# A change to a kernel

A Trainium2 kernel in Tile for eight cores. Each change is traced through the code before it is run; then its result is given, and at the end why.

## The inputs

From the reference program:

~~~python
D_MODEL = 2048
BATCH = 1
SEQ = 256
DEPTH = 1
DN_HEAD_DIM = 128
DN_HEADS = (D_MODEL // 2) // DN_HEAD_DIM
DN_WIDTH = DN_HEADS * DN_HEAD_DIM
CONV_WIDTH = 4
CHUNK = 64
POOL_WINDOWS = (2, 4, 8, 16)
POOL_GROUPS = len(POOL_WINDOWS)
POOL_WIDTH = D_MODEL - DN_WIDTH
POOL_GROUP_DIM = POOL_WIDTH // POOL_GROUPS
MIX_WIDTH = DN_WIDTH + POOL_WIDTH
IN_COLS = 4 * DN_WIDTH + 2 * DN_HEADS + POOL_WIDTH
N_EXPERTS = 16
N_GROUPS = 4
EXPERTS_PER_GROUP = N_EXPERTS // N_GROUPS
TOP_K = 2
D_EXPERT = 1024
DISPATCH_BLOCK = 128
PLE_DIM = 256
ALPHA = (2.0 * DEPTH) ** 0.25
BETA_INIT = (8.0 * DEPTH) ** -0.25
LN_EPS = 1e-5
RMS_EPS = 1e-6
kernel_name = "hybrid_deltanet_pool_groupmoe_deepnorm"
_drawn_inputs = setup_float32
def setup_float32(seed: int = 0) -> dict:
    key = jax.random.key(0)
    ks = jax.random.split(key, 24)
    f32 = jnp.float32
    nrm = lambda k, shape: jax.random.normal(k, shape, f32)
    dt = jnp.exp(jax.random.uniform(ks[5], (DEPTH, DN_HEADS), f32, math.log(1e-3), math.log(1e-1)))
    return {
        "x": nrm(ks[0], (BATCH, SEQ, D_MODEL)),
        "p": nrm(ks[1], (DEPTH, BATCH, SEQ, PLE_DIM)),
        "w_in": nrm(ks[2], (DEPTH, D_MODEL, IN_COLS)) * D_MODEL ** -0.5,
        "conv_w": nrm(ks[3], (DEPTH, CONV_WIDTH, 3 * DN_WIDTH)) * CONV_WIDTH ** -0.5,
        "a_log": jnp.log(jax.random.uniform(ks[4], (DEPTH, DN_HEADS), f32, 1.0, 16.0)),
        "dt_bias": dt + jnp.log(-jnp.expm1(-dt)),
        "dn_norm_w": 1.0 + 0.02 * nrm(ks[6], (DEPTH, DN_HEAD_DIM)),
        "pool_w": nrm(ks[7], (DEPTH, POOL_GROUPS, POOL_GROUP_DIM, POOL_GROUP_DIM)) * POOL_GROUP_DIM ** -0.5,
        "pool_scale": 1.0 + 0.1 * nrm(ks[8], (DEPTH, POOL_WIDTH)),
        "w_out": nrm(ks[9], (DEPTH, MIX_WIDTH, D_MODEL)) * (MIX_WIDTH ** -0.5 * BETA_INIT),
        "ln1_g": 1.0 + 0.02 * nrm(ks[10], (DEPTH, D_MODEL)),
        "ln1_b": 0.02 * nrm(ks[11], (DEPTH, D_MODEL)),
        "w_router": nrm(ks[12], (D_MODEL, N_EXPERTS)) * D_MODEL ** -0.5,
        "b_router": 0.01 * nrm(ks[13], (N_EXPERTS,)),
        "w_e_gate": nrm(ks[14], (DEPTH, N_EXPERTS, D_MODEL, D_EXPERT)) * D_MODEL ** -0.5,
        "w_e_up": nrm(ks[15], (DEPTH, N_EXPERTS, D_MODEL, D_EXPERT)) * D_MODEL ** -0.5,
        "w_e_down": nrm(ks[16], (DEPTH, N_EXPERTS, D_EXPERT, D_MODEL)) * (D_EXPERT ** -0.5 * BETA_INIT),
        "ln2_g": 1.0 + 0.02 * nrm(ks[17], (DEPTH, D_MODEL)),
        "ln2_b": 0.02 * nrm(ks[18], (DEPTH, D_MODEL)),
        "w_ple_proj": nrm(ks[19], (DEPTH, PLE_DIM, D_MODEL)) * (PLE_DIM ** -0.5 * BETA_INIT),
        "w_ple_gate": nrm(ks[20], (DEPTH, D_MODEL, D_MODEL)) * D_MODEL ** -0.5,
    }
def setup_float32(seed=0):
    import zlib
    import numpy as np
    out = dict(_drawn_inputs(seed))
    spreads = {}
    factors = {'dn_norm_w': 3.555, 'ln2_g': 2.948, 'ln2_b': 2.963}
    for name, (base, spread) in spreads.items():
        noise = np.random.default_rng([zlib.crc32(name.encode()), seed]).standard_normal(out[name].shape)
        drawn = base * np.exp(spread * noise) if base else spread * noise
        out[name] = __import__('jax').numpy.asarray(drawn.astype(out[name].dtype))
    for name, factor in factors.items():
        out[name] = (out[name] * factor).astype(out[name].dtype)
    return out
def setup_inputs():
    return {k: jnp.asarray(v).astype(jnp.bfloat16) for k, v in setup_float32(0).items()}
~~~

## The kernel

This version passes the check below. Parts that the changes do not touch are left out, as marked.

~~~python
import math
import ml_dtypes
import numpy as np
import concourse.bass as bass
import concourse.tile as tile
from concourse import mybir
from concourse.kernels.custom_comms.mesh import tile_mesh_allgather_device
BF = mybir.dt.bfloat16
F32 = mybir.dt.float32
F16 = mybir.dt.float16
I32 = mybir.dt.int32
ALU = mybir.AluOpType
ACT = mybir.ActivationFunctionType
AX = mybir.AxisListType
GROUP = [list(range(8))]
ALPHA = 2.0 ** 0.25
CORES = ("core_a", "core_b", "hbm")
WIN = 64
RING = 14
DEPTH = 4
DBG = None
def input_shard_spec():
# ... lines 23 to 46 left out
    cb = np.concatenate(blocks, 1).astype(ml_dtypes.bfloat16)
# ... lines 48 to 55 left out
def kernel(tc, ins, outs):
# ... lines 57 to 61 left out
    SYNC = mybir.DependencyInfo(mybir.DependencyClass.Sync, mybir.DependencyReason.DATA)
    chain = []
    def wload(o, i):
        ins_ = nc.sync.dma_start(out=o, in_=i)
        if len(chain) >= DEPTH:
            tc.add_manual_dep(ins_.ins, chain[-DEPTH].ins.name, SYNC, reason="limit queued loads")
        chain.append(ins_)
        return ins_
    def dbg(name, ap):
        if DBG is not None:
            DBG(nc, name, ap)
    V, S, G, T = nc.vector, nc.scalar, nc.gpsimd, nc.tensor
    streams = iter(range(100))
    def allgather(o, i, pat):
        tile_mesh_allgather_device(tc, o, i, pat, replica_groups=GROUP, stream=next(streams))
# ... lines 77 to 79 left out
    with cpool_cm as cp, wpool_cm as wp, ppool_cm as pp:
        psb = [pp.tile([128, 2, 256], F32, name=f"psb{i}") for i in range(4)]
        turn = [0]
        def bank():
            turn[0] += 1
            return psb[turn[0] % 4]
        def psum(name, shape=(128, 512), dt=F32):
            v = bank()[:].rearrange("p a b -> p (a b)")
            if dt != F32:
                v = v.bitcast(dt)
            v = v[0:shape[0], 0:math.prod(shape[1:])]
            names = "abcd"[:len(shape) - 1]
            if len(names) > 1:
                v = v.rearrange(f"p ({' '.join(names)}) -> p {' '.join(names)}", **dict(zip(names, shape[1:])))
            return v
        def ctile(shape, dt, name, tag=None):
            return cp.tile(list(shape), dt, name=name, tag=tag or name)
        apool_cm = tc.sbuf_pool(name="pa", bufs=1)
        with apool_cm as ap_:
            def at(shape, dt, name, tag=None, bufs=1):
                return ap_.tile(list(shape), dt, name=name, tag=tag or name, bufs=bufs)
            ms_cm = tc.manual_schedule(engines={mybir.EngineType.PE})
            ms_cm.__enter__()
            wz = ctile([128, 512], BF, "wz")
# ... lines 104 to 107 left out
            cb = ctile([128, 8, 128], BF, "cb")
# ... lines 109 to 117 left out
            def load_head(t):
                for q in range(2):
                    wload(wq4[t][:, 8 * q:8 * q + 8], w_in[:, 8 * q:8 * q + 8, bass.ds(pid * 128 + t * 1024, 128)])
# ... lines 121 to 150 left out
            identf = ctile([128, 128], F32, "identf")
# ... lines 152 to 161 left out
            V.memset(eps6[:, 2:3], 1e-5)
            gu_ps = []
            for i in range(4):
                t_ = pp.tile([128, 2, 256], F32, name=f"gu_ps{i}")
                gu_ps.append(t_)
            wos = [at([128, 8, 256], BF, f"wo{w}", tag=f"wq{w}") for w in range(2)]
            wov = ins["w_out"][0].rearrange("(w r p) c -> p w r c", w=2, p=128)
            wload(wos[1][:], wov[:, 1])
            wload(wos[0][:], wov[:, 0])
            xs_ = at([128, 2, 256], BF, "xs_")
            lnrows = at([8, 4, 256], BF, "lnrows")
            for k, nm in enumerate(("ln1_g", "ln1_b", "ln2_g", "ln2_b")):
                nc.gpsimd.dma_start(out=lnrows[:, k, :], in_=ins[nm][0].rearrange("(r c) -> r c", r=8))
            wr = at([128, 16, 16], BF, "wr")
            nc.gpsimd.dma_start(out=wr[:], in_=ins["w_router"].rearrange("(p j) e -> p j e", j=16))
            ln1p = at([128, 2, 16], BF, "ln1p")
            nc.gpsimd.dma_start(out=ln1p[:, 0], in_=ins["ln1_g"][0].rearrange("(p j) -> p j", j=16))
            nc.gpsimd.dma_start(out=ln1p[:, 1], in_=ins["ln1_b"][0].rearrange("(p j) -> p j", j=16))
            wrs = at([128, 2, 16], BF, "wrs")
            nc.gpsimd.dma_start(out=wrs[:], in_=ins["w_router"][bass.ds(pid * 256, 256), :].rearrange("(k p) e -> p k e", p=128))
            brb = at([128, 16], BF, "brb")
            nc.gpsimd.dma_start(out=brb[:], in_=ins["b_router"].rearrange("(a e) -> a e", a=1).to_broadcast([128, 16]))
            g1s = at([128, 2], BF, "g1s")
            nc.gpsimd.dma_start(out=g1s[:], in_=ins["ln1_g"][0, bass.ds(pid * 256, 256)].rearrange("(k p) -> p k", p=128))
            g2s = at([128, 2], BF, "g2s")
            nc.gpsimd.dma_start(out=g2s[:], in_=ins["ln2_g"][0, bass.ds(pid * 256, 256)].rearrange("(k p) -> p k", p=128))
            lnsl = ctile([128, 4, 256], BF, "lnsl")
            for k, nm in enumerate(("ln1_g", "ln1_b")):
                nc.gpsimd.dma_start(out=lnsl[:, k, :], in_=ins[nm][:, bass.ds(pid * 256, 256)].to_broadcast([128, 256]))
            guw = []
            def load_gu(e):
                t_ = wp.tile([128, 2, 16, 128], BF, name=f"guw{e}", tag="guw", bufs=RING)
                for k, nm in enumerate(("w_e_gate", "w_e_up")):
                    for q in range(2):
                        wload(t_[:, k, 8 * q:8 * q + 8].rearrange("p (j t) c -> p j t c", t=2),
                              ins[nm][0, e].rearrange("(j p t) c -> p j t c", j=8, t=2)[:, 4 * q:4 * q + 4])
                guw.append(t_)
            for e in range(RING):
                load_gu(e)
            def warm(n, bank=2):
                for i in range(n):
                    T.matmul(gu_ps[(bank + i) % 4 if n == 8 else bank][:].rearrange("p a b -> p (a b)"), lhsT=wz[:, 0:128], rhs=wz[:], start=True, stop=True)
            warm(8, 0)
            G.tensor_copy(out=xs_[:], in_=x[:, :, bass.ds(pid * 256, 256)])
            xT = at([128, 8, 2, 256], BF, "xT")
            for j in range(8):
                pt = psum("xt_ps", (128, 2, 2, 128), BF)
                for t in range(2):
                    for h in range(2):
                        T.transpose(pt[:, t, h, :], x[:, h, j * 256 + t * 128:j * 256 + (t + 1) * 128], ident)
                (V.tensor_copy if j % 2 == 0 else S.copy)(out=xT[:, j].rearrange("p t n -> p (t n)"), in_=pt[:].rearrange("p t h n -> p (t h n)"))
            pcw = psum("pcw", (128, 3, 4), BF)
            for t in range(3):
                T.transpose(pcw[:, t, :], cw4[:, t, :], ident[0:4, 0:4])
            cwT = at([128, 12], F32, "cwT")
            V.tensor_copy(out=cwT[:], in_=pcw[:].rearrange("p a b -> p (a b)"))
# ... lines 218 to 224 left out
            PJ = [gu_ps[3][:, 0], gu_ps[0][:, 0], gu_ps[1][:, 0], gu_ps[0][:, 1]]
            PU = [gu_ps[2][:, 0], gu_ps[3][:, 1]]
            def projmm(t, c):
                mm(PJ[t], wq4[t][:, c, :], xT[:, c // 2, c % 2, :], c == 0, c == 15)
            def sigmoid(i, nm, shape=(128, 256)):
                s_ = at(list(shape), F32, nm)
                S.activation(out=s_[:], in_=i, func=ACT.Exp, scale=-1.0)
                S.activation(out=s_[:], in_=s_[:], func=ACT.Ln, bias=1.0)
                S.activation(out=s_[:], in_=s_[:], func=ACT.Exp, scale=-1.0)
                return s_
            CV = {}
            def conv(t):
                y = at([128, 256], F32, f"cv{t}")
                S.mul(out=y[:], in_=PJ[t], mul=cwT[:, 4 * t + 3:4 * t + 4])
                for d in (1, 2, 3):
                    V.scalar_tensor_tensor(out=y[:, d:256], in0=PJ[t][:, 0:256 - d], scalar=cwT[:, 4 * t + 3 - d:4 * t + 4 - d], in1=y[:, d:256], op0=ALU.mult, op1=ALU.add)
                CV[t] = (y, sigmoid(y[:], f"sg{t}"))
            def l2a(t):
                conv(t)
                y, sg = CV[t]
                V.tensor_mul(out=y[:], in0=y[:], in1=sg[:])
                sq = at([128, 256], BF, f"sq{t}")
                V.tensor_mul(out=sq[:], in0=y[:], in1=y[:])
                CV[t] = (y, sg, sq)
            def l2b(t, o):
                y, sg, sq = CV[t]
                pss = psum("pss", (128, 256))
                mm(pss[:], ones_b[:], sq[:], True, True)
                S.activation(out=sg[:], in_=pss[:], func=ACT.Ln, bias=eps6[:, 0:1])
                if t == 0:
                    S.activation(out=sg[:], in_=sg[:], func=ACT.Exp, scale=-0.5, bias=eps6[:, 1:2])
                else:
                    S.activation(out=sg[:], in_=sg[:], func=ACT.Exp, scale=-0.5)
                V.tensor_mul(out=o, in0=y[:], in1=sg[:])
# ... lines 259 to 270 left out
            F = []
            def fill(n):
                for _ in range(min(n, len(F))):
                    F.pop(0)()
            def f_v():
                conv(2)
                V.tensor_mul(out=vT[:], in0=CV[2][0][:], in1=CV[2][1][:])
            def f_q():
                l2b(0, qT)
                V.tensor_mul(out=qd1[:], in0=qT[:, 128:256], in1=egB[:])
            def f_aq():
                paq = psum("paq", (128, 2, 128))
                for h in range(2):
                    mm(paq[:, h], kT[:, h * 128:(h + 1) * 128], qT[:, h * 128:(h + 1) * 128], True, True)
                V.tensor_mul(out=aq[:], in0=paq[:], in1=dec[:])
            def umm(h, c):
                mm(PU[h], xT[:, c // 2, c % 2, h * 128:(h + 1) * 128], wu[:, c, :], c == 0, c == 15)
                if c == 15:
                    S.copy(out=u[:, h], in_=PU[h])
            def f_tk():
                ptk = psum("ptk", (128, 4, 128), F16)
                for h in range(2):
                    T.transpose(ptk[:, h], kT[:, h * 128:(h + 1) * 128], id16[:])
                    T.transpose(ptk[:, 2 + h], vT[:, h * 128:(h + 1) * 128], id16[:])
                V.tensor_scalar(out=kdec0[:], in0=ptk[:, 0], scalar1=dec[:, 0, 127:128], scalar2=None, op0=ALU.mult)
                V.tensor_copy(out=vt[:], in_=ptk[:, 2:4])
            def f_z():
                sgz = sigmoid(PJ[3], "sgz")
                V.scalar_tensor_tensor(out=zs[:], in0=PJ[3], scalar=nwf[:, 0:1], in1=sgz[:], op0=ALU.mult, op1=ALU.mult)
            def f_pd():
                pd = psum("pd", (128, 2, 256))
                for k in range(2):
                    mm(pd[:, k, :], u[:, 0, k * 128:(k + 1) * 128], mtab[:, 0, :], True, False)
                    mm(pd[:, k, 128:256], u[:, 1, k * 128:(k + 1) * 128], mtab[:, 1, 128:256], False, True)
                S.copy(out=dT[:], in_=pd[:])
            def f_yp():
                pyp = psum("pyp", (128, 256))
                for k in range(2):
                    mm(pyp[:], pw[:, k], dT[:, k], k == 0, k == 1)
                V.tensor_scalar(out=y1[:, 1], in0=pyp[:], scalar1=nwf[:, 1:2], scalar2=None, op0=ALU.mult)
                allgather(evp[:], y1[:, 1], "R p f -> S p R f")
            def later(f, *args):
                F.append(lambda: f(*args))
# ... lines 314 to 380 left out
            BT = at([128, 2, 128], BF, "BT")
            for h in range(2):
                V.scalar_tensor_tensor(out=BT[:, h], in0=pkk[:, h], scalar=beta[:, h:h + 1], in1=dec[:, h], op0=ALU.mult, op1=ALU.mult)
            def evac(h, o, i):
                if h == 0:
                    V.tensor_copy(out=o, in_=i)
                else:
                    S.copy(out=o, in_=i)
# ... lines 389 to 400 left out
            X, XT = [None, None], [None, None]
# ... lines 402 to 503 left out
            def mixT(w, ev, k):
                for R in range(8):
                    T.matmul(pmT[:, k], lhsT=wos[w][:, R, k * 128:(k + 1) * 128], rhs=ev[:, R, :], start=w == 1 and R == 0 and k == 0, stop=w == 0 and R == 7, skip_group_check=True)
            def mix(w, ev, h):
                for R in range(8):
                    T.matmul(pm[:, h], lhsT=ev[:, R, h * 128:(h + 1) * 128], rhs=wos[w][:, R, :], start=w == 1 and R == 0 and h == 0, stop=w == 0 and R == 7, skip_group_check=True)
# ... lines 510 to 548 left out
            e2done = V.tensor_copy(out=e2i[:], in_=pl[:])
            with tc.issue_after(e2done.ins):
                for h in range(2):
                    V.scalar_tensor_tensor(out=e2r[:, h], in0=xs_[:, h], scalar=ALPHA, in1=pm[:, h], op0=ALU.mult, op1=ALU.add)
                for h in range(2):
                    V.scalar_tensor_tensor(out=r32[:, h], in0=xs_[:, h], scalar=ALPHA, in1=pm[:, h], op0=ALU.mult, op1=ALU.add)
                um1 = ctile([128, 128], BF, "um1")
                V.tensor_scalar(out=um1[:], in0=ustrict, scalar1=-1.0, scalar2=None, op0=ALU.add)
            dbg("r32", r32[:])
            with tc.issue_after(e2done.ins):
                plg = psum("plg", (128, 2, 2, 8), BF)
                for k in range(2):
                    for t in range(2):
                        T.transpose(plg[:, k, t, :], lnrows[:, k, t::2], ident[0:8, 0:8])
                gb1 = ctile([128, 2, 2, 8], F32, "gb1")
                V.tensor_copy(out=gb1[:], in_=plg[:])
                pl2 = psum("pl2", (128, 2, 2, 8), BF)
                for m in range(2):
                    for k in range(2):
                        T.transpose(pl2[:, m, k, :], lnrows[:, 2 + m, k * 128:(k + 1) * 128], ident[0:8, 0:8])
                gb2 = ctile([128, 2, 8, 2], BF, "gb2")
                V.tensor_copy(out=gb2[:].rearrange("p k r m -> p m k r"), in_=pl2[:])
                g2f = ctile([128, 2], F32, "g2f")
                V.tensor_copy(out=g2f[:], in_=g2s[:])
                io = ctile([128, 512], F16, "io")
                G.iota(io[:], [[1, 512]], base=0, channel_multiplier=0, allow_small_or_imprecise_dtypes=True)
                tm = ctile([128, 2, 16], F32, "tm")
                ti = ctile([128, 32], F32, "ti")
                G.iota(ti[:], [[0, 2], [1, 16]], base=0, channel_multiplier=0, allow_small_or_imprecise_dtypes=True)
                tiv = ti[:].rearrange("p (h e) -> p h e", h=2)
                V.tensor_scalar(out=tm[:], in0=tiv, scalar1=-(2.0 ** -21), scalar2=1.0, op0=ALU.mult, op1=ALU.add)
                pat = ctile([128, 32], F32, "pat")
                V.tensor_scalar(out=pat[:], in0=ti[:], scalar1=0.5, scalar2=None, op0=ALU.is_gt)
            warm(10, 3)
        bpool_cm = tc.sbuf_pool(name="pb", bufs=1, reuse_waits="tile")
        dpool_cm = tc.sbuf_pool(name="pdn", bufs=1, reuse_waits="tile")
        with dpool_cm as dp:
          hall = dp.tile([128, 9, 512], BF, name="hall")
          hidT = dp.tile([128, 768], BF, name="hidT")
          CwT = dp.tile([128, 4, 256], BF, name="CwT")
          ax1 = dp.tile([128, 2, 256], F32, name="ax1")
          axT = dp.tile([128, 2, 256], F32, name="axT")
          with bpool_cm as bp:
            def bt(shape, dt, name):
                return bp.tile(list(shape), dt, name=name)
            evf = ctile([128, 8, 2, 18], F32, "evf")
            allgather(evf[:].rearrange("p r h f -> p r (h f)"), e2i[:].rearrange("p h f -> p (h f)"), "R p f -> S p R f")
            evb = ctile([128, 8, 2, 256], BF, "evb", "x8")
            allgather(evb[:].rearrange("p r h f -> p r (h f)"), e2r[:].rearrange("p h f -> p (h f)"), "R p f -> S p R f")
            sm = bt([128, 2, 18], F32, "sm")
# ... lines 599 to 676 left out
            P = bt([128, 2, 512], BF, "P")
# ... lines 678 to 694 left out
            def disp(i, h):
                R, t = i // 2, i % 2
                if h == 0:
                    pxgs[i] = psum("pxg")
                mm(pxgs[i][:], ns[h][R // 2][:, (R % 2) * 256 + t:(R % 2 + 1) * 256:2], P[:, h], h == 0, h == 1)
                if h == 0:
                    return
                if t == 0:
                    V.tensor_scalar(out=xgv[:, R, t, :], in0=pxgs[i][:], scalar1=gb1[:, 0, t, R:R + 1], scalar2=gb1[:, 1, t, R:R + 1], op0=ALU.mult, op1=ALU.add)
                else:
                    S.activation(out=xgv[:, R, t, :], in_=pxgs[i][:], func=ACT.Identity, scale=gb1[:, 0, t, R:R + 1], bias=gb1[:, 1, t, R:R + 1])
# ... lines 706 to 715 left out
            _, nn_pe = nc.values_load_multi_w_load_instructions(cnt[0:1, 2, 0:5], [mybir.EngineType.PE], min_val=0, max_val=256, skip_runtime_bounds_check_because="an expert has at most 256 tokens")
            _, st_v = nc.values_load_multi_w_load_instructions(cnt[0:1, 0, :], [mybir.EngineType.DVE], min_val=0, max_val=512, skip_runtime_bounds_check_because="an expert's first row is a sum of counts, at most 512")
            _, st_a = nc.values_load_multi_w_load_instructions(cnt[0:1, 0, :], [mybir.EngineType.Activation], min_val=0, max_val=512, skip_runtime_bounds_check_because="an expert's first row is a sum of counts, at most 512")
            gsem = tc.alloc_semaphore("gsem")
            xes = {}
            SECS = [(0, 2), (2, 4), (6, 4), (10, 4), (14, 2)]
            def window(i):
                e, m = SECS[i]
                xe = bp.tile([128, 4, 16, WIN], BF, name="xe", bufs=2)
                for q in range(m):
                    w_ = V.tensor_copy(out=xe[:, q], in_=xg[:, bass.ds(st_v[e + q], 8192)].rearrange("p (c n) -> p c n", n=512)[:, :, 0:WIN])
                    xes.setdefault("first", w_)
                xes[i] = xe
            window(0)
            firstx = xes["first"]
            with tc.issue_after(firstx.ins):
                V.memset(hall[:, 8, :], 0.0)
            for i, (e, m) in enumerate(SECS):
                for k in range(m):
                    if e + k >= RING:
                        load_gu(e + k)
                if i + 1 < len(SECS):
                    window(i + 1)
                xe = xes[i]
                gus = gu_ps[0:m] if i % 2 == 0 else [bank() for q in range(m)]
                with tc.tile_critical(done={(gsem, 1): [wz, *gus, *guw[e:e + m], xe, xg]}):
                    with T.If(nn_pe[i] > WIN):
                        def over(c, first, lastc):
                            for q in range(m):
                                for k in range(2):
                                    if c is None:
                                        l_, r_ = wz[:, 0:128], wz[:, 0:256 - WIN]
                                    else:
                                        l_ = guw[e + q][:, k].rearrange("p c n -> p (c n)")[:, bass.ds(c * 128, 128)]
                                        r_ = xg[:, bass.ds(st_pe[e + q] + c * 512 + WIN, 256 - WIN)]
                                    mm(gus[q][:, k, WIN:256], l_, r_, first, lastc)
                        over(None, True, False)
                        with T.Fori(0, 16) as c:
                            over(c, False, False)
                        over(None, False, True)
                    for q in range(m):
                        for k in range(2):
                            for c in range(16):
                                last = mm(gus[q][:, k, 0:WIN], guw[e + q][:, k, c, :], xe[:, q, c, :], c == 0, c == 15)
                    last.then_inc(gsem, 1)
                for q in range(m):
                    h1 = bp.tile([128, 256], F32, name="h1", bufs=2)
                    S.activation(out=h1[:], in_=gus[q][:, 0], func=ACT.Silu)
                    V.tensor_tensor(out=hidT[:, bass.ds(st_v[e + q], 256)], in0=h1[:], in1=gus[q][:, 1], op=ALU.mult)
            with tc.issue_after(firstx.ins):
                wsum = bt([128, 2], F32, "wsum")
                wk = bt([128, 2, 2], F32, "wk")
                for i, kk in enumerate((k1f, k2f)):
                    V.tensor_tensor(out=jk[:], in0=kk, in1=ex[:], op=ALU.mult)
                    V.tensor_reduce(out=wk[:, i], in_=jk[:], axis=AX.X, op=ALU.add)
                V.tensor_tensor(out=wsum[:], in0=wk[:, 0], in1=wk[:, 1], op=ALU.add)
                V.reciprocal(out=wsum[:], in_=wsum[:])
                V.tensor_tensor(out=wk[:], in0=wk[:], in1=wsum[:].unsqueeze(1).to_broadcast([128, 2, 2]), op=ALU.mult)
                wd_ = bt([128, 2], F32, "wd_")
                V.tensor_tensor(out=wd_[:], in0=wk[:, 0], in1=wk[:, 1], op=ALU.subtract)
                Pw = bt([128, 2, 512], BF, "Pw")
                for h in range(2):
# ... lines 778 to 783 left out
                for h in range(2):
# ... lines 785 to 788 left out
                    for k in range(2):
                        T.transpose(pxt[:, k], ax1[:, h, k * 128:(k + 1) * 128], identf[:])
                    V.tensor_copy(out=axT[:, :, h * 128:(h + 1) * 128], in_=pxt[:])
                for k in range(2):
                    V.tensor_scalar(out=axT[:, k], in0=axT[:, k], scalar1=g2f[:, k:k + 1], scalar2=None, op0=ALU.mult)
          epool_cm = tc.sbuf_pool(name="pe", bufs=1, reuse_waits="tile")
          with epool_cm as ep:
            def et(shape, dt, name):
                return ep.tile(list(shape), dt, name=name)
            wds = {}
            for e, m in [(i, 2) for i in range(0, 14, 2)] + [(14, 1), (15, 1)]:
                t_ = wp.tile([128, m, 8, 256], BF, name=f"wd{e}", tag="guw", bufs=RING)
                for k in range(m):
                    for q in range(2):
                        wload(t_[:, k, 4 * q:4 * q + 4], ins["w_e_down"][0, e + k].rearrange("(r p) c -> p r c", p=128)[:, 4 * q:4 * q + 4])
                    wds[e + k] = (t_, k)
            allgather(hall[:, 0:8, :], hidT[:, 0:512], "R p f -> S p R f")
            YT = [et([128, 768], BF, f"YT{k}") for k in range(2)]
            dsem = tc.alloc_semaphore("dsem")
            pb_ = et([128, 2, 256], BF, "pb_")
            wload(pb_[:], ins["p"][0, 0].rearrange("(h p) k -> p h k", p=128))
            wpp = et([128, 2, 256], BF, "wpp")
            wload(wpp[:], ins["w_ple_proj"][0].rearrange("(k p) c -> p k c", p=128))
            wg = wp.tile([128, 8, 2, 256], BF, name="wg", tag="guw", bufs=RING)
            wgv = ins["w_ple_gate"][0].rearrange("(r k p) c -> p r k c", r=8, k=2)
            wload(wg[:, 0:4], wgv[:, 0:4])
            wload(wg[:, 4:8], wgv[:, 4:8])
            for k, nm in enumerate(("ln2_g", "ln2_b")):
                wload(lnsl[:, 2 + k, :], ins[nm][:, bass.ds(pid * 256, 256)].to_broadcast([128, 256]))
            warm(20)
            ms_cm.__exit__(None, None, None)
            ms2 = tc.manual_schedule(engines={mybir.EngineType.PE, mybir.EngineType.DVE, mybir.EngineType.Activation})
            ms2.__enter__()
            mh = et([128, 2], F32, "mh")
            V.memset(mh[:, 0:1], -0.5)
            V.memset(mh[:, 1:2], 0.5)
            hes = []
            hf = hall[:].rearrange("p r n -> p (r n)")
            DSECS = [(0, 2, 0), (2, 4, 1), (6, 4, 2), (10, 2, 3), (12, 2, 3), (14, 1, 4), (15, 1, 4)]
            def hwin(i):
                if i >= len(DSECS):
                    return
                e, m, _ = DSECS[i]
                he = ep.tile([128, m, 8, WIN], BF, name=f"he{e}")
                for q in range(m):
                    V.tensor_copy(out=he[:, q], in_=hf[:, bass.ds(st_v[e + q], 4096)].rearrange("p (r n) -> p r n", n=512)[:, :, 0:WIN])
                hes.append(he)
            hwin(0)
            hwin(1)
            for i, (e, m, c_) in enumerate(DSECS):
                nb = (m + 1) // 2
                if i in (1, 3, 4):
                    bk = [bank() for _ in range(2 * nb)]
                elif i == 6:
                    bk = gu_ps[2:4]
                else:
                    bk = gu_ps[0:2 * nb]
                yv = lambda q, k: bk[k * nb + q // 2][:, q % 2]
                if i > 2:
                    for _ in range(2 if m > 1 else 1):
                        T.matmul(bk[0][:].rearrange("p a b -> p (a b)"), lhsT=wz[:, 0:128], rhs=wz[:], start=True, stop=True)
                hwin(i + 2)
                he = hes[i]
                wt = lambda q: wds[e + q][0][:, wds[e + q][1]]
                tl = list({id(wds[e + q][0]): wds[e + q][0] for q in range(m)}.values())
                with tc.tile_critical(done={(dsem, 1): [wz, *bk, *tl, he, hall]}):
                    with T.If(nn_pe[c_] > WIN):
                        def over2(c, first, lastc):
                            for q in range(m):
                                for k in range(2):
                                    if c is None:
                                        l_, r_ = wz[:, 0:128], wz[:, 0:256 - WIN]
                                    else:
                                        l_ = wt(q).rearrange("p r c -> p (r c)")[:, bass.ds(c * 256 + k * 128, 128)]
                                        r_ = hf[:, bass.ds(st_pe[e + q] + c * 512 + WIN, 256 - WIN)]
                                    mm(yv(q, k)[:, WIN:256], l_, r_, first, lastc)
                        over2(None, True, False)
                        with T.Fori(0, 8) as c:
                            over2(c, False, False)
                        over2(None, False, True)
                    for q in range(m):
                        for k in range(2):
                            for R in range(8):
                                last = mm(yv(q, k)[:, 0:WIN], wt(q)[:, R, k * 128:(k + 1) * 128], he[:, q, R, :], R == 0, R == 7)
                    last.then_inc(dsem, 1)
                for q in range(m):
                    V.tensor_copy(out=YT[0][:, bass.ds(st_v[e + q], 256)], in_=yv(q, 0))
                    S.copy(out=YT[1][:, bass.ds(st_a[e + q], 256)], in_=yv(q, 1))
            ppT = psum("ppT", (128, 2, 2, 128), BF)
            for h in range(2):
                for k in range(2):
                    T.transpose(ppT[:, k, h], pb_[:, h, k * 128:(k + 1) * 128], ident)
            pT = et([128, 2, 256], BF, "pT")
            S.copy(out=pT[:], in_=ppT[:].rearrange("p k h n -> p k (h n)"))
            Y = et([128, 4, 256], BF, "Y")
            for g in range(2):
                py_ = psum("py_", (128, 2, 2, 128), BF)
                for q in range(2):
                    for k in range(2):
                        T.transpose(py_[:, q, k], YT[k][:, (2 * g + q) * 128:(2 * g + q + 1) * 128], ident)
                (V.tensor_copy if g == 0 else S.copy)(out=Y[:, 2 * g:2 * g + 2], in_=py_[:].rearrange("p q k c -> p q (k c)"))
            r2 = et([128, 2, 256], F32, "r2")
            jk2 = et([128, 256], F32, "jk2")
            ev4 = []
            hp = et([128, 2, 256], F32, "hp")
            ppp = gu_ps[1]
            for h in range(2):
                for k in range(2):
                    mm(ppp[:, h], pT[:, k, h * 128:(h + 1) * 128], wpp[:, k], k == 0, k == 1)
            S.mul(out=hp[:], in_=ppp[:], mul=0.5)
            for h in range(2):
                hs = slice(h * 128, (h + 1) * 128)
                e4i = et([128, 130], F32, f"e4i{h}")
                e4b = e4i[:, 0:128].bitcast(BF)
                pr2 = psum("pr2", (128, 256))
                prt2 = psum("prt2", (128, 2, 128))
                for q in range(4):
                    mm(pr2[:], CwT[:, q, hs], Y[:, q], q == 0, q == 3)
                for k in range(2):
                    for q in range(4):
                        mm(prt2[:, k], Y[:, q, k * 128:(k + 1) * 128], CwT[:, q, hs], q == 0, q == 3)
                V.scalar_tensor_tensor(out=r2[:, h], in0=pr2[:], scalar=1.0, in1=ax1[:, h], op0=ALU.mult, op1=ALU.add, accum_out=e4i[:, 128:129])
                S.activation(out=jk2[:], in_=r2[:, h], func=ACT.Square, accum_out=e4i[:, 129:130])
                for k in range(2):
                    V.scalar_tensor_tensor(out=e4b[:, k * 128:(k + 1) * 128], in0=prt2[:, k], scalar=g2f[:, k:k + 1], in1=axT[:, k, hs], op0=ALU.mult, op1=ALU.add)
                ev = et([128, 8, 130], F32, f"ev4{h}")
                allgather(ev[:], e4i[:], "R p f -> S p R f")
                ev4.append(ev)
            dbg("r2", r2[:])
            ov = out[0].rearrange("(h p) (r c) -> p r h c", p=128, r=8)
            r2g = et([128, 2, 256], F32, "r2g")
            for h in range(2):
                V.tensor_tensor(out=r2g[:, h], in0=r2[:, h], in1=lnsl[:, 2], op=ALU.mult)
            hpb = et([128, 2, 256], F32, "hpb")
            for h in range(2):
                V.tensor_tensor(out=hpb[:, h], in0=hp[:, h], in1=lnsl[:, 3], op=ALU.add)
            pgw2 = psum("pgw2", (2, 256))
            for R in range(8):
                for k in range(2):
                    mm(pgw2[:], gb2[:, k, R, :], wg[:, R, k, :], R == 0 and k == 0, R == 7 and k == 1)
            gw = et([2, 256], F32, "gw")
            S.copy(out=gw[:], in_=pgw2[:])
            ms = [et([128, 2], F32, f"ms{h}") for h in range(2)]
            va2 = [et([128, 2], F32, f"va2{h}") for h in range(2)]
            rs2 = [et([128, 2], F32, f"rs2{h}") for h in range(2)]
            msT = [et([2, 128], F32, f"msT{h}") for h in range(2)]
            x2 = et([128, 2, 256], F32, "x2")
            lo = et([128, 2, 256], F32, "lo")
            pg = [psum("pg", (128, 256)) for h in range(2)]
            def stat(h):
                sm2 = et([128, 2], F32, f"sm2{h}")
                V.tensor_reduce(out=sm2[:], in_=ev4[h][:, :, 128:130].rearrange("p r f -> p f r"), axis=AX.X, op=ALU.add)
                V.tensor_scalar(out=ms[h][:, 0:1], in0=sm2[:, 0:1], scalar1=-1.0 / 2048, scalar2=None, op0=ALU.mult)
                V.tensor_scalar(out=va2[h][:, 0:1], in0=sm2[:, 1:2], scalar1=1.0 / 2048, scalar2=None, op0=ALU.mult)
                V.scalar_tensor_tensor(out=va2[h][:, 1:2], in0=ms[h][:, 0:1], scalar=ms[h][:, 0:1], in1=va2[h][:, 0:1], op0=ALU.mult, op1=ALU.min)
                V.tensor_scalar(out=va2[h][:, 0:1], in0=va2[h][:, 0:1], scalar1=va2[h][:, 1:2], scalar2=1e-5, op0=ALU.subtract, op1=ALU.add)
                G.tensor_tensor(out=rs2[h][:, 0:1], in0=va2[h][:, 0:1], in1=mh[:, 0:1], op=ALU.pow)
            def stat2(h):
                V.tensor_mul(out=ms[h][:, 1:2], in0=va2[h][:, 0:1], in1=rs2[h][:, 0:1])
                V.tensor_scalar(out=rs2[h][:, 1:2], in0=rs2[h][:, 0:1], scalar1=0.5, scalar2=None, op0=ALU.mult)
            def gate(h, Rs):
                for R in Rs:
                    for k in range(2):
                        mm(pg[h][:], ev4[h][:, R, k * 64:(k + 1) * 64].bitcast(BF), wg[:, R, k, :], R == 0 and k == 0, False)
            def msrow(h):
                pms = psum("pms", (2, 128))
                T.transpose(pms[:], ms[h][:], identf[:])
                S.copy(out=msT[h][:], in_=pms[:])
            def close(h):
                mm(pg[h][:], msT[h][:], gw[:], False, True)
                S.activation(out=lo[:, h], in_=pg[h][:], func=ACT.Tanh, scale=rs2[h][:, 1:2])
            def normed(h):
                V.scalar_tensor_tensor(out=x2[:, h], in0=lnsl[:, 2], scalar=ms[h][:, 0:1], in1=r2g[:, h], op0=ALU.mult, op1=ALU.add)
                V.scalar_tensor_tensor(out=x2[:, h], in0=x2[:, h], scalar=rs2[h][:, 0:1], in1=hpb[:, h], op0=ALU.mult, op1=ALU.add)
            def store(h):
                V.tensor_mul(out=lo[:, h], in0=lo[:, h], in1=hp[:, h])
                e5i = et([128, 256], BF, f"e5i{h}")
                V.tensor_tensor(out=e5i[:], in0=lo[:, h], in1=x2[:, h], op=ALU.add)
                ev5 = et([128, 8, 256], BF, f"ev5{h}")
                allgather(ev5[:], e5i[:], "R p f -> S p R f")
                nc.sync.dma_start(out=ov[:, :, h, :], in_=ev5[:])
# ... lines 970 to 972 left out
            msrow(0)
            stat(1)
            gate(1, range(4))
            close(0)
            normed(0)
            stat2(1)
            msrow(1)
            normed(1)
            store(0)
            gate(1, range(4, 8))
            close(1)
            store(1)
            ms2.__exit__(None, None, None)
~~~

## The check

Each version is built for the chip and then run in the instruction-level simulator with its race detector on. The run must end, and the outputs must be finite and agree with the reference within bounds. A version can fail by a data race, a semaphore race, a deadlock, NaN or inf, wrong values, a read of memory that it has not written, or a refusal by the build. The simulator fills memory that was never written with NaN and refuses most reads of bytes that still belong to an earlier tile. Tile gives a tile its slot at its first write; tiles of one tag take their slots in the order in which the code first writes them, while other ready work may be reordered; a deadlock over slots is found when the kernel is built.

## Change 1, to the kernel above

~~~diff
--- before.py
+++ after.py
@@ -186,11 +186,12 @@
             g2s = at([128, 2], BF, "g2s")
             nc.gpsimd.dma_start(out=g2s[:], in_=ins["ln2_g"][0, bass.ds(pid * 256, 256)].rearrange("(k p) -> p k", p=128))
             lnsl = ctile([128, 4, 256], BF, "lnsl")
-            for k, nm in enumerate(("ln1_g", "ln1_b")):
-                nc.gpsimd.dma_start(out=lnsl[:, k, :], in_=ins[nm][:, bass.ds(pid * 256, 256)].to_broadcast([128, 256]))
             guw = []
             def load_gu(e):
-                t_ = wp.tile([128, 2, 16, 128], BF, name=f"guw{e}", tag="guw", bufs=RING)
+                if e == RING:
+                    t_ = ctile([128, 2, 16, 128], BF, f"guw{e}", "x8")
+                else:
+                    t_ = wp.tile([128, 2, 16, 128], BF, name=f"guw{e}", tag="guw", bufs=RING)
                 for k, nm in enumerate(("w_e_gate", "w_e_up")):
                     for q in range(2):
                         wload(t_[:, k, 8 * q:8 * q + 8].rearrange("p (j t) c -> p j t c", t=2),
@@ -566,8 +567,17 @@
                 for m in range(2):
                     for k in range(2):
                         T.transpose(pl2[:, m, k, :], lnrows[:, 2 + m, k * 128:(k + 1) * 128], ident[0:8, 0:8])
-                gb2 = ctile([128, 2, 8, 2], BF, "gb2")
-                V.tensor_copy(out=gb2[:].rearrange("p k r m -> p m k r"), in_=pl2[:])
+                gb2 = ctile([128, 2, 8, 6], BF, "gb2")
+                for i in range(3):
+                    V.tensor_copy(out=gb2[:, :, :, 2 * i:2 * i + 2].rearrange("p k r m -> p m k r"), in_=pl2[:])
+                selr = at([8, 128], BF, "selr")
+                V.tensor_copy(out=selr[:], in_=cb[0:8, 0, bass.ds(pid, 1)].to_broadcast([8, 128]))
+                for m in range(2):
+                    pln = psum("pln", (128, 2, 256))
+                    mm(pln[:].rearrange("p a b -> p (a b)"), selr[:], lnrows[:, 2 * m:2 * m + 2, :].rearrange("p a b -> p (a b)"), True, True)
+                    S.copy(out=lnsl[:, 2 * m:2 * m + 2], in_=pln[:])
+                mask6 = ctile([6, 1], F32, "mask6")
+                V.scalar_tensor_tensor(out=mask6[:], in0=identf[0:6, 4:5], scalar=-1.0, in1=identf[0:6, 5:6], op0=ALU.mult, op1=ALU.subtract)
                 g2f = ctile([128, 2], F32, "g2f")
                 V.tensor_copy(out=g2f[:], in_=g2s[:])
                 io = ctile([128, 512], F16, "io")
@@ -813,8 +823,6 @@
             wgv = ins["w_ple_gate"][0].rearrange("(r k p) c -> p r k c", r=8, k=2)
             wload(wg[:, 0:4], wgv[:, 0:4])
             wload(wg[:, 4:8], wgv[:, 4:8])
-            for k, nm in enumerate(("ln2_g", "ln2_b")):
-                wload(lnsl[:, 2 + k, :], ins[nm][:, bass.ds(pid * 256, 256)].to_broadcast([128, 256]))
             warm(20)
             ms_cm.__exit__(None, None, None)
             ms2 = tc.manual_schedule(engines={mybir.EngineType.PE, mybir.EngineType.DVE, mybir.EngineType.Activation})
@@ -835,7 +843,8 @@
                 hes.append(he)
             hwin(0)
             hwin(1)
-            for i, (e, m, c_) in enumerate(DSECS):
+            def down(i):
+                e, m, c_ = DSECS[i]
                 nb = (m + 1) // 2
                 if i in (1, 3, 4):
                     bk = [bank() for _ in range(2 * nb)]
@@ -874,39 +883,35 @@
                 for q in range(m):
                     V.tensor_copy(out=YT[0][:, bass.ds(st_v[e + q], 256)], in_=yv(q, 0))
                     S.copy(out=YT[1][:, bass.ds(st_a[e + q], 256)], in_=yv(q, 1))
-            ppT = psum("ppT", (128, 2, 2, 128), BF)
-            for h in range(2):
-                for k in range(2):
-                    T.transpose(ppT[:, k, h], pb_[:, h, k * 128:(k + 1) * 128], ident)
-            pT = et([128, 2, 256], BF, "pT")
-            S.copy(out=pT[:], in_=ppT[:].rearrange("p k h n -> p k (h n)"))
             Y = et([128, 4, 256], BF, "Y")
-            for g in range(2):
+            r2 = et([128, 2, 256], F32, "r2")
+            jk2 = et([128, 256], F32, "jk2")
+            hp = et([128, 2, 256], BF, "hp")
+            ev4, acc = [], {}
+            def turned(g):
                 py_ = psum("py_", (128, 2, 2, 128), BF)
                 for q in range(2):
                     for k in range(2):
                         T.transpose(py_[:, q, k], YT[k][:, (2 * g + q) * 128:(2 * g + q + 1) * 128], ident)
-                (V.tensor_copy if g == 0 else S.copy)(out=Y[:, 2 * g:2 * g + 2], in_=py_[:].rearrange("p q k c -> p q (k c)"))
-            r2 = et([128, 2, 256], F32, "r2")
-            jk2 = et([128, 256], F32, "jk2")
-            ev4 = []
-            hp = et([128, 2, 256], F32, "hp")
-            ppp = gu_ps[1]
-            for h in range(2):
-                for k in range(2):
-                    mm(ppp[:, h], pT[:, k, h * 128:(h + 1) * 128], wpp[:, k], k == 0, k == 1)
-            S.mul(out=hp[:], in_=ppp[:], mul=0.5)
-            for h in range(2):
+                if g == 0:
+                    V.tensor_copy(out=Y[:, 0:2], in_=py_[:].rearrange("p q k c -> p q (k c)"))
+                else:
+                    V.tensor_copy(out=Y[:, 2:4], in_=py_[:].rearrange("p q k c -> p q (k c)"))
+            def combine(h, g):
                 hs = slice(h * 128, (h + 1) * 128)
+                if g == 0:
+                    acc[h] = (psum("pr2", (128, 256)), psum("prt2", (128, 2, 128))) if h == 0 else (gu_ps[0][:, 0], gu_ps[1][:, 0].rearrange("p (k n) -> p k n", k=2))
+                pr2, prt2 = acc[h]
+                for q in (2 * g, 2 * g + 1):
+                    mm(pr2[:], CwT[:, q, hs], Y[:, q], q == 0, q == 3)
+                for k in range(2):
+                    for q in (2 * g, 2 * g + 1):
+                        T.matmul(prt2[:, k], lhsT=Y[:, q, k * 128:(k + 1) * 128], rhs=CwT[:, q, hs], start=q == 0 and k == 0, stop=q == 3, skip_group_check=True)
+            def send(h):
+                hs = slice(h * 128, (h + 1) * 128)
+                pr2, prt2 = acc[h]
                 e4i = et([128, 130], F32, f"e4i{h}")
                 e4b = e4i[:, 0:128].bitcast(BF)
-                pr2 = psum("pr2", (128, 256))
-                prt2 = psum("prt2", (128, 2, 128))
-                for q in range(4):
-                    mm(pr2[:], CwT[:, q, hs], Y[:, q], q == 0, q == 3)
-                for k in range(2):
-                    for q in range(4):
-                        mm(prt2[:, k], Y[:, q, k * 128:(k + 1) * 128], CwT[:, q, hs], q == 0, q == 3)
                 V.scalar_tensor_tensor(out=r2[:, h], in0=pr2[:], scalar=1.0, in1=ax1[:, h], op0=ALU.mult, op1=ALU.add, accum_out=e4i[:, 128:129])
                 S.activation(out=jk2[:], in_=r2[:, h], func=ACT.Square, accum_out=e4i[:, 129:130])
                 for k in range(2):
@@ -914,6 +919,28 @@
                 ev = et([128, 8, 130], F32, f"ev4{h}")
                 allgather(ev[:], e4i[:], "R p f -> S p R f")
                 ev4.append(ev)
+            for i in range(6):
+                down(i)
+            turned(0)
+            down(6)
+            combine(0, 0)
+            turned(1)
+            combine(1, 0)
+            combine(0, 1)
+            send(0)
+            combine(1, 1)
+            send(1)
+            ppT = psum("ppT", (128, 2, 2, 128), BF)
+            for h in range(2):
+                for k in range(2):
+                    T.transpose(ppT[:, k, h], pb_[:, h, k * 128:(k + 1) * 128], ident)
+            pT = et([128, 2, 256], BF, "pT")
+            S.copy(out=pT[:], in_=ppT[:].rearrange("p k h n -> p k (h n)"))
+            ppp = gu_ps[2]
+            for h in range(2):
+                for k in range(2):
+                    mm(ppp[:, h], pT[:, k, h * 128:(h + 1) * 128], wpp[:, k], k == 0, k == 1)
+            S.mul(out=hp[:], in_=ppp[:], mul=0.5)
             dbg("r2", r2[:])
             ov = out[0].rearrange("(h p) (r c) -> p r h c", p=128, r=8)
             r2g = et([128, 2, 256], F32, "r2g")
@@ -922,18 +949,21 @@
             hpb = et([128, 2, 256], F32, "hpb")
             for h in range(2):
                 V.tensor_tensor(out=hpb[:, h], in0=hp[:, h], in1=lnsl[:, 3], op=ALU.add)
-            pgw2 = psum("pgw2", (2, 256))
+            pgw2 = psum("pgw2", (6, 256))
             for R in range(8):
                 for k in range(2):
                     mm(pgw2[:], gb2[:, k, R, :], wg[:, R, k, :], R == 0 and k == 0, R == 7 and k == 1)
-            gw = et([2, 256], F32, "gw")
-            S.copy(out=gw[:], in_=pgw2[:])
+            hi6 = et([6, 256], BF, "hi6")
+            gw6 = et([6, 256], BF, "gw6")
+            S.copy(out=hi6[:], in_=pgw2[:])
+            V.scalar_tensor_tensor(out=gw6[:], in0=hi6[:], scalar=mask6[:, 0:1], in1=pgw2[:], op0=ALU.mult, op1=ALU.add)
             ms = [et([128, 2], F32, f"ms{h}") for h in range(2)]
             va2 = [et([128, 2], F32, f"va2{h}") for h in range(2)]
             rs2 = [et([128, 2], F32, f"rs2{h}") for h in range(2)]
-            msT = [et([2, 128], F32, f"msT{h}") for h in range(2)]
+            msT = [et([6, 128], BF, f"msT{h}") for h in range(2)]
+            m6 = [et([128, 3, 2], BF, f"m6{h}") for h in range(2)]
             x2 = et([128, 2, 256], F32, "x2")
-            lo = et([128, 2, 256], F32, "lo")
+            lo = et([128, 2, 256], BF, "lo")
             pg = [psum("pg", (128, 256)) for h in range(2)]
             def stat(h):
                 sm2 = et([128, 2], F32, f"sm2{h}")
@@ -946,20 +976,23 @@
             def stat2(h):
                 V.tensor_mul(out=ms[h][:, 1:2], in0=va2[h][:, 0:1], in1=rs2[h][:, 0:1])
                 V.tensor_scalar(out=rs2[h][:, 1:2], in0=rs2[h][:, 0:1], scalar1=0.5, scalar2=None, op0=ALU.mult)
+                V.tensor_copy(out=m6[h][:, 0::2, :], in_=ms[h][:].unsqueeze(1).to_broadcast([128, 2, 2]))
+                V.tensor_tensor(out=m6[h][:, 1], in0=ms[h][:], in1=m6[h][:, 0], op=ALU.subtract)
             def gate(h, Rs):
                 for R in Rs:
                     for k in range(2):
                         mm(pg[h][:], ev4[h][:, R, k * 64:(k + 1) * 64].bitcast(BF), wg[:, R, k, :], R == 0 and k == 0, False)
             def msrow(h):
-                pms = psum("pms", (2, 128))
-                T.transpose(pms[:], ms[h][:], identf[:])
+                pms = psum("pms", (6, 128), BF)
+                T.transpose(pms[:], m6[h][:].rearrange("p a b -> p (a b)"), ident)
                 S.copy(out=msT[h][:], in_=pms[:])
             def close(h):
-                mm(pg[h][:], msT[h][:], gw[:], False, True)
+                mm(pg[h][:], msT[h][:], gw6[:], False, True)
                 S.activation(out=lo[:, h], in_=pg[h][:], func=ACT.Tanh, scale=rs2[h][:, 1:2])
             def normed(h):
-                V.scalar_tensor_tensor(out=x2[:, h], in0=lnsl[:, 2], scalar=ms[h][:, 0:1], in1=r2g[:, h], op0=ALU.mult, op1=ALU.add)
-                V.scalar_tensor_tensor(out=x2[:, h], in0=x2[:, h], scalar=rs2[h][:, 0:1], in1=hpb[:, h], op0=ALU.mult, op1=ALU.add)
+                E = V if h == 0 else G
+                E.scalar_tensor_tensor(out=x2[:, h], in0=lnsl[:, 2], scalar=ms[h][:, 0:1], in1=r2g[:, h], op0=ALU.mult, op1=ALU.add)
+                E.scalar_tensor_tensor(out=x2[:, h], in0=x2[:, h], scalar=rs2[h][:, 0:1], in1=hpb[:, h], op0=ALU.mult, op1=ALU.add)
             def store(h):
                 V.tensor_mul(out=lo[:, h], in0=lo[:, h], in1=hp[:, h])
                 e5i = et([128, 256], BF, f"e5i{h}")
@@ -976,8 +1009,8 @@
             close(0)
             normed(0)
             stat2(1)
+            normed(1)
             msrow(1)
-            normed(1)
             store(0)
             gate(1, range(4, 8))
             close(1)
~~~

### Trace

1. Hunks in order.
 - The two gpsimd loads of `lnsl[:, 0:2]` go. `load_gu(14)` takes a `ctile` under tag `x8` instead of a slot of `guw`.
 - `gb2` widens from 2 to 6 in its last dim. New are `selr` [8,128], two `pln` banks that write `lnsl[:, 0:4]`, and `mask6` [6,1].
 - The two loads of `lnsl[:, 2:4]` go.
 - The down loop becomes `down(i)`. The rest is split into `turned`, `combine`, `send`; `hp` becomes BF; h=1 sums sit in `gu_ps[0]`, `gu_ps[1]`; `ppp` moves to `gu_ps[2]`.
 - `pgw2` has 6 rows, with `hi6`, `gw6`, `m6`; `msT` is BF [6,128]; `lo` is BF.
 - `msrow` transposes BF; `normed(1)` goes to gpsimd and before `msrow(1)`.

2. Does `guw14` fit its slot, and who held it? It is 2·16·128·2 = 8192 bytes per partition. `evb`, also `x8`, is 8·2·256·2 = 8192. The slot does not grow. `evb` is first written by its allgather, ahead of the section loop; `load_gu(14)` is called at i=4. With the order of first writes within a tag, `guw14` waits for `evb`'s release. Readers of `evb` are in left-out lines; printed consumers downstream (`ns`, `xg`) come before `window(0)`.

3. Can that wait close a cycle? The load sits on the sync queue, and `wload` holds each load behind the one four earlier, so guw15 and the wd loads can stand behind it. A release of `evb` needs its readers, which compute from gathered activations, not from expert 14 weights. Sections 0..3 use guw0..13, all loaded earlier. Section 4 needs 14 and 15. guw15 is now the 15th tile of the ring and takes guw0's slot, free after section 0's critical block. Then 9 wd tiles and wg: index 24, which needs guw10's slot, freed by section 3. No edge points back.

4. Does the critical section see the new tile? `guw.append(t_)` still runs in order 14, 15, so `guw[e:e + m]` at e=14 is [guw14, guw15]. `over` uses the same shape. Consistent.

5. Is `lnsl` correct? `lnrows[:, k, :]` holds row r = elements r·256..r·256+255 of vector k. `selr` is column pid of `cb[0:8, 0, :]` broadcast to 128. If block 0 is the identity (contents left out), `selr.T @ lnrows[:, 2m:2m+2]` gives row pid on every partition, the old slice pid*256. For m=0 that is ln1 g,b; for m=1 it is ln2 g,b. Output is 512 fp32, one 2 KiB bank. One product of 1.0 with a bf16 value and seven zeros is exact, and ScalarE rounds back to the same bf16. `pid` is defined in left-out lines; whether it has a value for DVE is not shown.

6. Is `lnsl` read before its new write? Printed reads are `r2g`, `hpb` and `normed`, all at the end. Readers of the ln1 half are not printed; `ax1`, its likely user, is made after this block. `lnrows` is loaded by four gpsimd DMAs before and already read by the transposes for `plg`. The removed loads carried no waits other than their own.

7. Two more `psum` calls shift the rotation by 2. Does a live bank get overwritten? `pm` is read by `e2r` and `r32` just above; `pl` by `e2done`. `plg` and `pl2` are evacuated in the block. Each reuse is a tracked write on one tile, so it waits for readers. Held banks hidden in left-out lines are not visible.

8. May `turned(0)` run before expert 15? It reads `YT[k][:, 0:256]`. Experts write 256 columns at `st`. Counts sum to 512 and each is at most 256, so st[15] = 512 − count ≥ 256, and `down(6)` cannot change columns 0..255. Are those all written? Expert windows start at 0, each start is at most 256 past the last, and st[14]+256 ≥ 256. Yes. The write of `down(6)` after the transpose is a WAR on `YT` that Tile orders.

9. Banks in the tail. Call `turned(0)` t; h=0 `pr2` t+1, `prt2` t+2; `turned(1)` t+3; `ppT` t again, after its copy. h=1 sums go to `gu_ps[0]`, `gu_ps[1]`, last used by `down(5)` and evacuated to `YT`. `down(6)` uses `gu_ps[2:4]`, before `ppp` in `gu_ps[2]`. `pgw2` t+1, `pg` t+2 and t+3; `pms` follows on t and t+1 unless left-out calls intervene; by then `hi6` and `gw6` are program-earlier readers.

10. Accumulation of `prt2` over two visits: start only at q=0, k=0. That clears the whole bank's bits, as the Trainium skill says for first_mm on its zero region. k=1, q=0 finds clear bits and overwrites; q=1 adds; the second visit has q=2,3, no start, and adds to both halves. `pr2` has its own bank, one start at q=0. No other start touches these four banks between visits: `turned(1)` is on t+3. `send(0)` follows `combine(0, 1)`, `send(1)` follows `combine(1, 1)`.

11. Closures: `down` reads `hes[i]` after `hwin(i + 2)`; with `hwin(0)`, `hwin(1)` ahead, i=0 appends he 2, i=4 appends 6, i=5 none. `bk`, `yv` and `wt` are local to each call.

12. Does the split product hold? m6 rows 2a+b: rows 0,1 and 4,5 are the bf16 high part of `ms`, rows 2,3 the remainder. `gb2` repeats the pair thrice, so pgw2's rows repeat. `mask6` = −I[:,4] − I[:,5] is −1 on rows 4 and 5, else zero. `gw6` is high part on rows 0..3, remainder on 4,5. The sum is hi·hi + lo·hi + hi·lo; lo·lo is lost, about 2^-16 relative. Good.

13. Do `hi6` on ScalarE and `gw6` on DVE collide on `pgw2`? `gw6` reads `hi6`, so they are ordered. It has one PSUM tensor input.

14. `msrow`: input [128,6] bf16, output (6,128) bf16, 128 elements, even and unit step, so each lands at its address.

15. `normed(1)` on gpsimd: `lnsl`, `ms`, `r2g`, `hpb`, `x2` are all SBUF, so no PSUM access. It needs `ms[:, 0]` and `rs2[:, 0]` from `stat(1)`. The second instruction reads `x2` of the first, on the same partitions. The Trainium skill does not say which engines take `scalar_tensor_tensor`; gpsimd already runs `tensor_tensor` here. `store(1)` waits on `x2`.

16. BF `hp` and `lo` round by about 2^-9 relative on terms whose result is stored in BF anyway. Space: `selr` 256, `gb2` +128 bytes, `hp` and `lo` together −2048. Small.

17. The riskiest access is `turned(0)` ahead of `down(6)`, closed by counts of at most 256 out of 512; next is `guw14` in `x8`, closed by the equal 8192 bytes and readers that need no expert weight. What remains is unseen: `pid` on DVE and block 0 of `cb`. No printed line fails, so a pass is forecast.

Verdict before the run: it passes the check (chance of passing: 82 in 100).

### Result

The version was refused by the build.

~~~text
ValueError: I-2761: Engine Pool is invalid for TensorScalarPtr instruction. Must be DVE. A scalar_tensor_tensor runs only on the Vector engine (DVE), and the compiler refuses the program. Use nc.vector.scalar_tensor_tensor
~~~

## Trying a fix

The build rejects a `scalar_tensor_tensor` issued on Pool: the message names it TensorScalarPtr and says that it must run on DVE. Change 1 sets this off with `E = V if h == 0 else G` in `normed`. At `normed(1)` E is gpsimd, and both `E.scalar_tensor_tensor` lines that write `x2[:, 1]` go to Pool. At `normed(0)` they stay on DVE. Step 15 checked the memories and left the instruction's engine open; the `G.tensor_tensor` in `stat` is another instruction and shows nothing for this one. A repair has to give both instructions to DVE for either h. The line that picks E is the one place that does so for both, and it is itself the fault. The early place of `normed(1)` stays. No other printed `scalar_tensor_tensor` is issued on gpsimd.

~~~diff
--- before.py
+++ after.py
@@ -991,5 +991,5 @@
                 S.activation(out=lo[:, h], in_=pg[h][:], func=ACT.Tanh, scale=rs2[h][:, 1:2])
             def normed(h):
-                E = V if h == 0 else G
+                E = V
                 E.scalar_tensor_tensor(out=x2[:, h], in0=lnsl[:, 2], scalar=ms[h][:, 0:1], in1=r2g[:, h], op0=ALU.mult, op1=ALU.add)
                 E.scalar_tensor_tensor(out=x2[:, h], in0=x2[:, h], scalar=rs2[h][:, 0:1], in1=hpb[:, h], op0=ALU.mult, op1=ALU.add)
~~~

Both halves of `x2` now come from the engine that the message demands, with unchanged operands. DVE runs `normed(1)` after `stat2(1)`, which already needs the Pool result `rs2[1][:, 0:1]`, so no new wait can close a cycle, and no byte of memory is added. The risk is a second fault that the refusal hid: `pid` as an offset on DVE for `selr`, block 0 of `cb`, or a bank held in left-out lines. Those weigh less than the closed fault. Chance of passing: 83 in 100.

The patched version passed the check.

The run confirms that the build accepts `E = V` and the check passes; the patched version was not run on a chip. The patch cures the fault for the check and adds no wait. It gives up the use of gpsimd for `normed(1)`. "A repair has to give both instructions to DVE" is too strong: the arithmetic could be rewritten in `tensor_tensor`, a form that `stat` already issues on Pool.

## Why change 1 failed

The build accepts a `scalar_tensor_tensor` on the Vector engine alone, and change 1 issued two of them on Pool. The rule comes from the build's message. Before the change the same two lines in `normed` named `V` directly, for both values of `h`, and that alone kept them legal.

On a chip. The build refuses this version, so no program exists and nothing reaches a chip.

The trace in hindsight. Step 15 reached the place and let it go. It raised the question "which engines take `scalar_tensor_tensor`" and then leaned on "gpsimd already runs `tensor_tensor` here". That is a different instruction, so it does not vouch for this one. Step 17 then dropped the open question: it named `turned(0)` and `guw14` as the risks and said "No printed line fails".

The printed code gave a warning. Before the change every printed `scalar_tensor_tensor` is on `V`, while printed compute on `G` is only `tensor_copy`, `iota` and `tensor_tensor`. So the change made the first printed use of that instruction on Pool. This was a hint, not proof.

The deciding counts of steps 2, 3, 8 and 10 hold. The patched version passed with `pid` on DVE and block 0 of `cb` as the change used them, so the two points that step 17 left unseen hid no fault that the check finds.

To carry over. When a change moves an instruction to another engine, check that this very instruction is allowed there; a `scalar_tensor_tensor` is accepted only on the Vector engine, and a legal `tensor_tensor` on gpsimd does not vouch for it.
